# A change to a kernel

A Trainium2 kernel in Tile. Each change is traced through the code before it is run; then its result is given, and at the end why.

## The inputs

From the reference program:

~~~python
D_MODEL = 2048
BATCH = 1
SEQ = 256
DEPTH = 1
MEM_LEN = 256
N_BRANCH = 4
MIX_WIDTH = D_MODEL // 4
NSA_HEAD_DIM = 64
NSA_HEADS = MIX_WIDTH // NSA_HEAD_DIM
NSA_KV_GROUPS = 2
NSA_GQA = NSA_HEADS // NSA_KV_GROUPS
NSA_N_BRANCH = 3
NSA_CMP_LEN = 32
NSA_CMP_STRIDE = 16
NSA_SEL_BLOCK = 64
NSA_N_SEL = 16
NSA_WINDOW = 512
NSA_Q_BLOCK = 128
NSA_FORCE_SCORE = 1e6
HGRN_HEAD_DIM = 128
HGRN_HEADS = MIX_WIDTH // HGRN_HEAD_DIM
HGRN_CHUNK = 64
HGRN_F_MIN = 1e-6
POOL_WINDOWS = (2, 4, 8, 16)
POOL_GROUPS = 4
POOL_GROUP_DIM = MIX_WIDTH // POOL_GROUPS
SG_CHUNK = 128
SG_HEADS = 4
SG_HEAD_DIM = MIX_WIDTH // SG_HEADS
X_HEADS = 4
X_HEAD_DIM = 128
X_WIDTH = X_HEADS * X_HEAD_DIM
D_FF = 5632
CONV_WIDTH = 3
LN_EPS = 1e-5
NEG_INF = -1e30
DEEPNORM_ALPHA = (2 * DEPTH) ** 0.25
DEEPNORM_BETA = (8 * DEPTH) ** -0.25
W_IN_COLS = sum(IN_SPLITS)
kernel_name = 'hybrid_nsa_hgrn2_pool_sgu_deepnorm'
~~~

The reference program's inputs, by name, type and shape:

~~~text
x: float32 [1, 256, 2048]
mem: float32 [1, 256, 2048]
w_in: float32 [1, 2048, 13080]
nsa_cmp_pos: float32 [1, 2, 32, 64]
nsa_cmp_w: float32 [1, 2, 32, 64, 64]
hgrn_lb_logits: float32 [1, 512]
hgrn_norm_g: float32 [1, 512]
pool_w: float32 [1, 4, 128, 128]
pool_scale: float32 [1, 512]
sg_ln_g: float32 [1, 512]
sg_ln_b: float32 [1, 512]
sg_w: float32 [1, 4, 128, 128]
sg_b: float32 [1, 4, 128]
w_branch: float32 [1, 4, 512, 2048]
w_mix_out: float32 [1, 2048, 2048]
ln_mix_g: float32 [1, 2048]
ln_mix_b: float32 [1, 2048]
mem_ln_g: float32 [2048]
mem_ln_b: float32 [2048]
xattn_q: float32 [1, 2048, 512]
xattn_k: float32 [1, 2048, 512]
xattn_v: float32 [1, 2048, 512]
xattn_o: float32 [1, 512, 2048]
ln_x_g: float32 [1, 2048]
ln_x_b: float32 [1, 2048]
ffn_in: float32 [1, 2048, 11264]
ffn_conv_w: float32 [1, 3, 5632]
ffn_conv_b: float32 [1, 5632]
ffn_out: float32 [1, 5632, 2048]
ln_ffn_g: float32 [1, 2048]
ln_ffn_b: float32 [1, 2048]
~~~

## The kernel

This version passes the check below. Parts that the changes do not touch are left out, as marked.

~~~python
from contextlib import ExitStack
import numpy as np
import concourse.bass as bass
import concourse.tile as tile
from concourse import mybir
from concourse._compat import with_exitstack
F32 = mybir.dt.float32
F32R = mybir.dt.float32r
AF = mybir.ActivationFunctionType
ALU = mybir.AluOpType
AX = mybir.AxisListType
P = 128
T = 256
D = 2048
FF = 5632
EPS = 1e-5
ALPHA = 2.0 ** 0.25
NEG = -1e32
C_ID = 0
C_D0 = 128
C_D1 = 256
C_DC = 512
C_RM = 544
C_EPS = 545
C_MEMG = 546
C_MEMB = 562
C_MIXG = 578
C_MIXB = 594
C_LXG = 610
C_LXB = 626
C_PSC = 642
C_CW = 646
C_CB = 778
C_POS = 822
C_SEL = 886
C_END = 1014
LEVELS = (64, 32, 16, 8, 4, 2, 1)
CH_F, CH_Q, CH_I, CH_G = "hf", "hq", "hi", "hg"
@with_exitstack
def trunk_kernel(ctx: ExitStack, tc: tile.TileContext, A, out: bass.AP):
    nc = tc.nc
    ctx.enter_context(tc.manual_schedule())
    p_raw = ctx.enter_context(tc.tile_pool(name="raw", bufs=3))
    p_wh = ctx.enter_context(tc.tile_pool(name="wh", bufs=4))
    p_wl = ctx.enter_context(tc.tile_pool(name="wl", bufs=4))
    p_g = ctx.enter_context(tc.tile_pool(name="g", bufs=32))
    p_h = ctx.enter_context(tc.tile_pool(name="h", bufs=8))
    p_c = ctx.enter_context(tc.tile_pool(name="c", bufs=1))
    p_s = ctx.enter_context(tc.tile_pool(name="s", bufs=8))
    p_mm = ctx.enter_context(tc.tile_pool(name="mm", bufs=4, space=bass.MemoryType.PSUM))
    p_sd = ctx.enter_context(tc.tile_pool(name="sd", bufs=4, space=bass.MemoryType.PSUM))
    uid = [0]
    def nm(s):
        uid[0] += 1
        return f"{s}_{uid[0]}"
    def g_tile(shape, dt=F32, s="g"):
        return p_g.tile(shape, dt, tag="g", name=nm(s))
    def h_tile(shape, dt=F32, s="h"):
        return p_h.tile(shape, dt, tag="h", name=nm(s))
    def s_tile(n, s="s"):
        return p_s.tile([P, n], F32, tag=f"s{n}", name=nm(s))
    def mm_ps(s="mm"):
        return p_mm.tile([P, 512], F32, tag="mm", name=nm(s))
    def sd_ps(s="sd"):
        return p_sd.tile([P, 512], F32, tag="sd", name=nm(s))
    def rf(ap):
        return ap.bitcast(F32)
    V, S, G, PE = nc.vector, nc.scalar, nc.gpsimd, nc.tensor
    def split(h_out, l_out, src):
        S.copy(h_out, src)
        V.tensor_sub(l_out, src, rf(h_out))
    units = A["units"]
    st = {"dma": 0, "prep": 0}
    raws = {}
    preps = {}
    xraw = []
    XT = []
    def issue_x(k0, n):
        r = xraw[k0 // 4]
        nc.sync.dma_start(r[:, k0 % 4:k0 % 4 + n, :], A["xT"][:, k0:k0 + n, :])
    def issue_dma():
        u = st["dma"]
        if u >= len(units):
            return
        src, n = units[u]
        if u < 4:
            xraw.append(g_tile([P, 4, T], s="xtraw"))
        r = p_raw.tile([P, 4, n], F32, tag="raw", name=nm("raw"))
        rr = r.rearrange("p a n -> p (a n)")
        if u == 0:
            issue_x(0, 1)
            for q in range(4):
                nc.sync.dma_start(rr[:, q * n:(q + 1) * n], src[:, q * n:(q + 1) * n])
                if q < 3:
                    issue_x(q + 1, 1)
        else:
            if u < 4:
                issue_x(4 * u, 4)
            nc.sync.dma_start(rr, src)
        raws[u] = r
        st["dma"] += 1
    deep = 290
    spill = {i for i in range(8, deep) if i % 3 == 2}
    def prep_one():
        i = st["prep"]
        u, hh = divmod(i, 2)
        if u >= len(units):
            return
        while st["dma"] <= u:
            issue_dma()
        n = units[u][1]
        r = raws[u]
        if i in spill:
            wh, wl = g_tile([P, 2, n], F32R, s="wh"), g_tile([P, 2, n], F32R, s="wl")
        else:
            wh = p_wh.tile([P, 2, n], F32R, tag="wh", name=nm("wh"))
            wl = p_wl.tile([P, 2, n], F32R, tag="wl", name=nm("wl"))
        if i < 8:
            x2 = g_tile([P, 2, 2, T], F32R, s="xT")
            XT.append(x2)
            step_ = 1 if i < 2 else 2
            for q in range(0, 2, step_):
                split(x2[:, q:q + step_, 0, :], x2[:, q:q + step_, 1, :], xraw[u][:, 2 * hh + q:2 * hh + q + step_, :])
                split(wh[:, q:q + step_, :], wl[:, q:q + step_, :], r[:, 2 * hh + q:2 * hh + q + step_, :])
        else:
            split(wh, wl, r[:, 2 * hh:2 * hh + 2, :])
        preps[i] = (wh, wl)
        st["prep"] += 1
        if hh == 1:
            del raws[u]
            issue_dma()
    cur = [0]
    def next_half(ahead=None):
        i = cur[0]
        cur[0] += 1
        if ahead is None:
            ahead = 4 if 8 <= i < deep - 4 else 2
        prep_to(i + ahead)
        return preps.pop(i)
    def prep_to(i):
        while st["prep"] <= min(i, 2 * len(units) - 1):
            prep_one()
    active = []
    def step():
        for gen in list(active):
            try:
                next(gen)
            except StopIteration:
                active.remove(gen)
    def drain():
        while active:
            step()
    def tm_half(ps, X, hb, nk, w, t):
        wh, wl = w
        n = wh.shape[2]
        for j in range(2):
            first = hb == 0 and j == 0
            last = hb == nk // 2 - 1 and j == 1
            xh = X[hb][:, j, 0, t * P:(t + 1) * P]
            xl = X[hb][:, j, 1, t * P:(t + 1) * P]
            PE.matmul(ps[:, :n], xh, wh[:, j, :], start=first, stop=False)
            PE.matmul(ps[:, :n], xh, wl[:, j, :], start=False, stop=False)
            PE.matmul(ps[:, :n], xl, wh[:, j, :], start=False, stop=last)
    def skewed(parts, evac, ahead=0):
        base = cur[0]
        ws = []
        for t in range(2):
            for k, (ps, X, hb, nk, ev) in enumerate(parts):
                if t == 0:
                    ws.append(next_half(min(2, len(parts) - 1 - k) if not ahead else ahead))
                tm_half(ps[t], X, hb, nk, ws[k], t)
                if ev is not None:
                    evac(ps[t], ev, t)
                if t == 1 and not ahead:
                    prep_to(base + len(parts) + k)
                step()
    def chunk_tm(X, nk, evac):
        ps = [mm_ps(), mm_ps()]
        for hb in range(nk // 2):
            w = next_half()
            for t in range(2):
                tm_half(ps[t], X, hb, nk, w, t)
            if hb == nk // 2 - 1:
                evac(ps)
            step()
    def chunk_fm(X, nk, evac, alloc=None):
        ps = [(alloc or mm_ps)() for _ in range(4)]
        for hb in range(nk // 2):
            wh, wl = next_half()
            for c in range(4):
                for j in range(2):
                    first = hb == 0 and j == 0
                    last = hb == nk // 2 - 1 and j == 1
                    x2 = X[hb][:, j, :, :].rearrange("p a t -> p (a t)")
                    if first:
                        PE.matmul(ps[c], wh[:, j, c * P:(c + 1) * P], x2, start=True, stop=False)
                    PE.matmul(ps[c][:, :T], wl[:, j, c * P:(c + 1) * P], X[hb][:, j, 0, :], start=False, stop=False)
                    if not first:
                        PE.matmul(ps[c], wh[:, j, c * P:(c + 1) * P], x2, start=False, stop=last)
            if hb == nk // 2 - 1:
                evac(ps)
            step()
    def fm_sum(dst, ps, scale=1.0, shape=None):
        tmp = h_tile([P, T], s="fmt")
        S.activation(tmp, ps[:, T:], AF.Copy, scale=scale)
        src, t2 = ps[:, :T], tmp[:, :]
        if shape is not None:
            src, t2 = shape(src), shape(t2)
        V.scalar_tensor_tensor(dst, src, scale, t2, op0=ALU.mult, op1=ALU.add)
    cst = p_c.tile([P, C_END], F32, tag="cst", name="cst")
    ident = cst[:, C_ID:C_ID + P]
    eps = cst[:, C_EPS:C_EPS + 1]
    def consts():
        while st["dma"] < 4:
            yield
        nc.sync.dma_start(cst, A["cst"])
    def load(name, shape, s, pool=g_tile):
        t_ = pool(shape, s=s)
        G.dma_start(t_, A[name])
        return t_
    def load_row(name, n, s, pool=h_tile):
        t_ = pool([P, n], s=s)
        G.dma_start(t_, A[name].partition_broadcast(P))
        return t_
    BR = {}
    def br_alloc(n):
        BR[n] = [g_tile([P, 2, 2, T], F32R, s=f"br{n}") for _ in range(2)]
    done = set()
    hg = {}
    def hg_f(ps):
        fs = g_tile([P, 2, 512], s="hgf")
        for t in range(2):
            S.activation(fs[:, t, :], ps[t], AF.Sigmoid)
        hg["f"] = fs
    def hg_q(ps):
        hg["qk"] = [g_tile([P, 4, 2, P], s="qk") for _ in range(2)]
        for h in range(4):
            tmp = h_tile([P, T], s="fmt")
            S.copy(tmp, ps[h][:, T:])
            for t in range(2):
                V.tensor_add(hg["qk"][t][:, h, 1, :], ps[h][:, t * P:(t + 1) * P], tmp[:, t * P:(t + 1) * P])
        hg["q_ok"] = True
    def hg_i(ps):
        iv = g_tile([P, 2, 512], s="hgi")
        for t in range(2):
            S.copy(iv[:, t, :], ps[t])
        hg["i"] = iv
    def hg_g(ps):
        sg = g_tile([P, 2, 512], s="hgs")
        ng = load_row("norm_g", 512, "ng")
        for t in range(2):
            S.activation(sg[:, t, :], ps[t], AF.Silu)
            V.tensor_mul(sg[:, t, :], sg[:, t, :], ng)
        hg["sg"] = sg
    def hgrn():
        while st["dma"] < 5:
            yield
        lg = h_tile([P, 512], s="lg")
        nc.sync.dma_start(lg, A["lb_logits"].partition_broadcast(P))
        lbt = h_tile([P, 512], s="lb")
        oml = h_tile([P, 512], s="oml")
        hgm_raw = g_tile([P, 1024], s="hgmr")
        nc.sync.dma_start(hgm_raw, A["hgM"][:, 0:1024])
        hgm_raw2 = h_tile([P, 512], s="hgmr2")
        nc.sync.dma_start(hgm_raw2, A["hgM"][:, 640:1152])
        yield
        V.tensor_sub(lbt, lg, lg)
        S.activation(lbt, lbt, AF.Exp)
        yield
        V.reciprocal(oml, lbt)
        yield
        V.tensor_mul(lbt, lbt, oml)
        V.tensor_sub(lbt, lbt, lbt)
        V.tensor_scalar(oml, lbt, -1.0, 1.0, op0=ALU.mult, op1=ALU.add)
        hgm = g_tile([P, 1024], F32R, s="hgm")
        G.tensor_copy(hgm, hgm_raw)
        hgm2 = h_tile([P, 512], F32R, s="hgm2")
        G.tensor_copy(hgm2, hgm_raw2)
        hmask = load("hgmask", [P, 8, P], "hmask")
        yield
        while "f" not in hg:
            yield
        fs = hg["f"]
        lf = g_tile([P, 2, 512], s="lf")
        for t in range(2):
            f = fs[:, t, :]
            V.tensor_mul(f, f, oml)
            V.tensor_add(f, f, lbt)
            V.tensor_scalar(f, f, 1e-6, None, op0=ALU.max)
            S.activation(lf[:, t, :], f, AF.Ln)
            V.tensor_scalar(f, f, -1.0, 1.0, op0=ALU.mult, op1=ALU.add)
# ... lines 292 to 294 left out
        for t in range(2):
            split(lh[:, t, :], ll[:, t, :], lf[:, t, :])
            yield
        while "q_ok" not in hg:
            yield
        qk = hg["qk"]
# ... lines 301 to 306 left out
        at = {}
        xs = {}
        def stage_a(h, t):
            x = g_tile([P, 8, P], s="X")
            for q in range(2):
                pe = sd_ps()
                for k, w in enumerate((lh, ll)):
                    c0 = t * P + q * 512
                    lhsT = w[:, t, h * P:(h + 1) * P]
                    rhs = hgm[:, c0:c0 + 512] if c0 + 512 <= 1024 else hgm2
                    PE.matmul(pe, lhsT, rhs, start=k == 0, stop=k == 1)
                S.activation(x[:, 4 * q:4 * q + 4, :], pe.rearrange("p (l t) -> p l t", l=4), AF.Exp)
            b = qk[t][:, h, :, :]
            ci, l0 = (0, 1) if t == 0 else (7, 0)
            V.tensor_mul(x[:, ci, :], x[:, ci, :], b[:, t, :])
            for n, m in enumerate(LEVELS):
                v = bass.AP(tensor=b.tensor, offset=b.offset, ap=[list(b.ap[0]), [2 * m, P // (2 * m)], [P + m, 2], [1, m]])
                xv = x[:, l0 + n, :].rearrange("p (b two m) -> p b two m", two=2, m=m)
                V.tensor_tensor(xv, xv, v, op=ALU.mult)
            xs[h, t] = (x, ci, l0)
        def stage_b(h, t):
            x, ci, l0 = xs[h, t]
            pm = g_tile([P, 8, P], s="Pm")
            for q in range(2):
                pp = sd_ps()
                for r in range(4):
                    n = 4 * q + r
                    o = pp[:, r * P:(r + 1) * P]
                    if n < 7:
                        PE.matmul(o, x[:, l0 + n, :], x[:, l0 + n, :], start=True, stop=True)
                    else:
                        PE.matmul(o, qk[t][:, h, 0, :], qk[t][:, h, 1, :], start=True, stop=True)
                V.tensor_mul(pm[:, 4 * q:4 * q + 4, :], pp.rearrange("p (l t) -> p l t", l=4), hmask[:, 4 * q:4 * q + 4, :])
            a = h_tile([P, 3, P], s="At") if t == 0 else at[h]
            at[h] = a
            V.tensor_reduce(out=a[:, t, :], in_=pm.rearrange("p l t -> p t l"), axis=AX.X, op=ALU.add)
            if t == 1:
# ... lines 344 to 347 left out
                del xs[h, 0], xs[h, 1]
        ot = [None, None]
        while "i" not in hg or "sg" not in hg:
            yield
        iv, sg = hg["i"], hg["sg"]
        on = g_tile([P, 2, 512], s="hgo")
        hss = s_tile(8, "hss")
        def stage_c(h):
            a = at[h]
            po = sd_ps()
            hs = slice(h * P, (h + 1) * P)
            PE.matmul(po[:, :P], a[:, 0, :], iv[:, 0, hs], start=True, stop=True)
            PE.matmul(po[:, P:2 * P], a[:, 2, :], iv[:, 0, hs], start=True, stop=False)
            PE.matmul(po[:, P:2 * P], a[:, 1, :], iv[:, 1, hs], start=False, stop=True)
            S.copy(on[:, :, hs], po[:, :2 * P].rearrange("p (t c) -> p t c", t=2))
            sq = h_tile([P, 2, P], s="sq")
            for t in range(2):
                S.activation(sq[:, t, :], on[:, t, hs], AF.Square, accum_out=hss[:, 2 * h + t:2 * h + t + 1])
        its = [(h, t) for h in range(4) for t in range(2)]
        for n, (h, t) in enumerate(its):
            stage_a(h, t)
            yield
            stage_b(h, t)
            if n >= 3 and t == 1:
                stage_c(h - 1)
        yield
# ... lines 374 to 410 left out
    def ns_q(ps):
        qt = g_tile([P, 4, T], s="nq")
        for j in range(4):
            fm_sum(qt[:, j, :], ps[j], scale=0.125)
        ns["q"] = qt
    def ns_v(ps):
        vp = ns["vp"]
        gs = s_tile(48, "gs")
        for t in range(2):
            pv = ps[t][:, :T].rearrange("p (b g e) -> p b g e", b=2, g=2)
            for g in range(2):
                S.copy(vp[:, t, :, g, 64 * g:64 * g + 64], pv[:, :, g, :])
            S.activation(gs[:, 24 * t:24 * t + 24], ps[t][:, T:T + 24], AF.Sigmoid)
        gv = gs[:, 0:24].rearrange("p (j n g) -> p j n g", j=4, n=3)[:, :, 0, :]
        V.tensor_scalar(gv, gv, cst[:, C_RM:C_RM + 1], None, op0=ALU.mult)
        ns["gs"] = gs
    def nsa_pre():
        ns["kb"] = g_tile([P, 2, 2, T], s="kb")
        G.memset(ns["kb"], 0.0)
        yield
        ns["vp"] = g_tile([P, 2, 2, 2, P], s="vp")
        G.memset(ns["vp"], 0.0)
        ns["kcb"] = p_c.tile([P, 2, 16], F32, tag="kcb", name="kcb")
        G.memset(ns["kcb"], 0.0)
        yield
    def nsa():
        while "kc" not in ns:
            yield
        wts = []
# ... lines 440 to 443 left out
        tbs = []
        for kv, nme in enumerate(("kc", "vc")):
            src = ns[nme]
            tb = h_tile([P, 32, 16], s="tb")
            V.memset(tb[:, :, 15:16], 0.0)
            ov = bass.AP(tensor=src.tensor, offset=src.offset, ap=[list(src.ap[0]), [1, 32], [16, 15]])
            pos = cst[:, C_POS + 32 * kv:C_POS + 32 * kv + 32]
            V.tensor_tensor(tb[:, :, 0:15], ov, pos.unsqueeze(2).to_broadcast([P, 32, 15]), op=ALU.add)
# ... lines 452 to 455 left out
        for kv in range(2):
            pc = sd_ps()
            for i in range(4):
                u = 4 * kv + i
                w = wts[u]
                for l in range(8):
                    tv = tbs[kv][:, 8 * i + l, :]
                    first, last = i == 0 and l == 0, i == 3 and l == 7
                    PE.matmul(pc[:16, :P], tv, w[:, l, :], start=first, stop=last)
                if u + 2 < 8:
                    w = g_tile([P, 8, P], s="wc")
# ... lines 467 to 481 left out
        for g in range(2):
            r = slice(64 * g, 64 * g + 64)
            S.copy(kcb[r, g, 0:15], pk[r, 0:15])
        while "q" not in ns or "gs" not in ns:
            yield
        qt, kb, vp, gs = ns["q"], ns["kb"], ns["vp"], ns["gs"]
# ... lines 488 to 518 left out
        def stage_s(j, t):
            n = P * (t + 1)
            dd = cst[:, C_D0:C_D0 + P] if t == 0 else cst[:, C_D1:C_D1 + T]
            sp = g_tile([P, 4, n], s="S")
            mx = s_tile(4, "mx")
            sm = s_tile(4, "sm4")
            lhsT = qt[:, j, t * P:(t + 1) * P]
            for b in range(2 - (t == 0)):
                ps = sd_ps()
                if t == 0:
                    PE.matmul(ps, lhsT, kbv[:, :, 0:P], start=True, stop=True)
                    for g in range(2):
                        V.scalar_tensor_tensor(sp[:, g::2, :], dd.unsqueeze(1).to_broadcast([P, 2, P]), 2.0 ** -(4 * g + j + 1),
                                               ps.rearrange("p (b g s) -> p b g s", b=2, g=2)[:, :, g, :], op0=ALU.mult, op1=ALU.add)
                else:
                    PE.matmul(ps, lhsT, kb[:, b, :, :].rearrange("p g s -> p (g s)"), start=True, stop=True)
                    for g in range(2):
# ... lines 536 to 542 left out
            for n_ in range(4):
                V.tensor_scalar(sp[:, n_, :], sp[:, n_, :], sm[:, n_:n_ + 1], None, op0=ALU.mult)
            pr[j, t] = sp
        pts = {}
        def stage_t(j, t):
            sp = pr.pop((j, t))
            pt_s = g_tile([P, t + 1, 4, P], s="PT")
            for k in range(t + 1):
                pt = sd_ps()
                for n_ in range(4):
                    PE.transpose(pt[:, n_ * P:(n_ + 1) * P], sp[:, n_, k * P:(k + 1) * P], ident)
                if k == 0:
                    S.copy(pt_s[:, k, :, :], pt.rearrange("p (n t) -> p n t", n=4))
                else:
                    V.tensor_copy(pt_s[:, k, :, :], pt.rearrange("p (n t) -> p n t", n=4))
            pts[j, t] = pt_s
# ... lines 559 to 571 left out
        its = [(j, t) for t in range(2) for j in range(4)]
        for n in range(len(its) + 3):
            if n >= 3:
                stage_o(*its[n - 3])
            if 2 <= n < len(its) + 2:
                stage_t(*its[n - 2])
            yield
            if n < len(its):
                stage_s(*its[n])
            yield
        done.add(0)
    pl = {}
    def pl_c(ps):
        c = g_tile([P, 2, 512], s="plc")
        for t in range(2):
            S.copy(c[:, t, :], ps[t])
        pl["c"] = c
    def pool_mix():
# ... lines 590 to 594 left out
        pw = load("pool_w", [P, 4, P], "pw", pool=h_tile)
        while "c" not in pl or 0 not in done:
            yield
        c = pl["c"]
        br_alloc(2)
        yield
        for g in range(4):
# ... lines 602 to 611 left out
            y = h_tile([P, T], s="ply")
            V.tensor_scalar(y, py[:, :T], cst[:, C_PSC + g:C_PSC + g + 1], None, op0=ALU.mult)
            o = BR[2][g // 2]
            split(o[:, g % 2, 0, :], o[:, g % 2, 1, :], y)
# ... lines 616 to 618 left out
    def sg_v(ps):
        v = g_tile([P, 2, 512], s="sgv")
        for t in range(2):
            S.activation(v[:, t, :], ps[t], AF.Gelu_apprx_tanh)
        sgs["v"] = v
    def sg_u(ps):
        u = g_tile([P, 4, T], s="sgu")
        for c in range(4):
            fm_sum(u[:, c, :], ps[c])
        S.activation(u, u, AF.Gelu_apprx_tanh)
        sgs["u"] = u
    def sgu():
        while "v" not in sgs or 0 not in done:
            yield
        lng = load_row("sg_ln_g", 512, "slg")
        lnb = load_row("sg_ln_b", 512, "slb")
        wm = load("sg_wT", [P, 4, P], "wm", pool=h_tile)
        G.affine_select(out=wm, in_=wm, pattern=[[0, 4], [1, P]], compare_op=ALU.is_ge, fill=0.0, base=0, channel_multiplier=-1)
        v = sgs["v"]
        yield
# ... lines 639 to 651 left out
        G.dma_start(sb, A["sg_b"].partition_broadcast(P))
        while "u" not in sgs:
            yield
        u = sgs["u"]
# ... lines 656 to 668 left out
        done.add(3)
    active.append(consts())
    active.append(hgrn())
    chunk_tm(XT, 16, hg_f)
    chunk_fm(XT, 16, hg_q)
    chunk_tm(XT, 16, hg_i)
    active.append(nsa_pre())
    chunk_tm(XT, 16, hg_g)
    chunk_fm(XT, 16, ns_kv)
    active.append(nsa())
    chunk_tm(XT, 16, ns_v)
    chunk_fm(XT, 16, ns_q)
    chunk_tm(XT, 16, sg_v)
    active.append(sgu())
    chunk_fm(XT, 16, sg_u)
    active.append(pool_mix())
    chunk_tm(XT, 16, pl_c)
    MT = []
    def to_fm(tm, dst):
        for t in range(2):
            pt = sd_ps()
            for k in range(4):
                PE.transpose(pt[:, k * P:(k + 1) * P], tm[:, t, k * P:(k + 1) * P], ident)
            for q in range(2):
                o = dst[q]
                split(o[:, :, 0, t * P:(t + 1) * P], o[:, :, 1, t * P:(t + 1) * P],
                      pt[:, q * 256:(q + 1) * 256].rearrange("p (j t) -> p j t", j=2))
            yield
    def merge(dc, m, k, n):
        sig = g_tile([P, 2, 512], s="sig")
        def ev_gate(ps):
            for t in range(2):
                S.activation(sig[:, t, :], ps[t], AF.Sigmoid)
        def ev_y(ps):
            for t in range(2):
                if k == 0:
                    V.tensor_mul(m[:, t, :], ps[t], sig[:, t, :])
                else:
                    V.tensor_mul(sig[:, t, :], ps[t], sig[:, t, :])
                    V.tensor_add(m[:, t, :], m[:, t, :], sig[:, t, :])
        chunk_tm(XT, 16, ev_gate)
        while n not in done:
            step()
        chunk_tm(BR[n], 4, ev_y)
    for dc in range(4):
        m = g_tile([P, 2, 512], s="m")
        for k, n in enumerate((1, 0, 2, 3)):
            merge(dc, m, k, n)
        dst = [g_tile([P, 2, 2, T], F32R, s="mT") for _ in range(2)]
        MT += dst
        active.append(to_fm(m, dst))
    drain()
    def ln_stats(stt, t):
        mv = s_tile(2, "mv")
        V.bn_aggr(mv, stt[:, t, :, :].rearrange("p a b -> p (a b)"))
        rs = s_tile(1, "rs")
        S.activation(rs, mv[:, 1:2], AF.Sqrt, bias=eps)
        V.reciprocal(rs, rs)
        nmr = s_tile(1, "nmr")
        V.tensor_scalar(nmr, mv[:, 0:1], rs, -1.0, op0=ALU.mult, op1=ALU.mult)
        return rs, nmr, mv
    def fm_ln(z, stt, cg, cb, dst):
        for t in range(2):
            rs, nmr, _ = ln_stats(stt, t)
            S.activation(z[0][:, t, :], z[0][:, t, :], AF.Identity, bias=nmr, scale=rs)
            yield
            for n in range(4):
                if n < 3:
                    S.activation(z[n + 1][:, t, :], z[n + 1][:, t, :], AF.Identity, bias=nmr, scale=rs)
                pt = sd_ps()
                for k in range(4):
                    PE.transpose(pt[:, k * P:(k + 1) * P], z[n][:, t, k * P:(k + 1) * P], ident)
                yield
                affine_split(pt, n, t, cg, cb, dst)
                yield
    def tm_ln(z, stt, t, cg, cb, dst, wait):
        rs, nmr, _ = ln_stats(stt, t)
        def norm(n):
            zz = z[n][:, t, :]
            S.activation(zz, zz, AF.Identity, bias=nmr, scale=rs)
        norm(0)
        for _ in range(wait):
            yield
        for n in range(4):
            if n < 3:
                norm(n + 1)
            pt = sd_ps()
            for k in range(4):
                PE.transpose(pt[:, k * P:(k + 1) * P], z[n][:, t, k * P:(k + 1) * P], ident)
            affine_split(pt, n, t, cg, cb, dst)
            yield
    def affine_split(pt, n, t, cg, cb, dst):
        full = h_tile([P, 4, P], s="lnf")
        for k in range(4):
            c = 4 * n + k
            S.activation(full[:, k, :], pt[:, k * P:(k + 1) * P], AF.Identity, bias=cst[:, cb + c:cb + c + 1], scale=cst[:, cg + c:cg + c + 1])
        for q in range(2):
            o = dst[2 * n + q]
            split(o[:, :, 0, t * P:(t + 1) * P], o[:, :, 1, t * P:(t + 1) * P], full[:, 2 * q:2 * q + 2, :])
    def tm_affine(z, i):
        gg, bb = load_gain(i)
        yield
        for t in range(2):
            for n in range(4):
                h, r = divmod(n, 2)
                zz = z[n][:, t, :]
                G.tensor_mul(zz, zz, gg[h][:, 512 * r:512 * r + 512])
                G.tensor_add(zz, zz, bb[h][:, 512 * r:512 * r + 512])
                yield
    def load_gain(i):
        res = []
        for k in range(2):
            row = []
            for h in range(2):
                t_ = g_tile([P, 1024], s="gain")
                G.dma_start(t_, A["lnv"][2 * i + k, 1024 * h:1024 * h + 1024].partition_broadcast(P))
                row.append(t_)
            res.append(row)
        return res
    def new_x(k, s):
        return [g_tile([P, 2, 2, T], F32R, s=s) for _ in range(k)]
    MEMT = []
    def mem_gen():
        mt = []
        stt = s_tile(48, "stt")
        stv = stt.rearrange("p (t n s) -> p t n s", t=2, n=4)
        for n in range(4):
            t_ = g_tile([P, 2, 512], s="mem")
            G.dma_start(t_, A["memr"][n])
            mt.append(t_)
        yield
        yield
        for n in range(4):
            for t in range(2):
                V.bn_stats(stv[:, t, n, :], mt[n][:, t, :])
            yield
        MEMT.extend(new_x(8, "memT"))
        yield from fm_ln(mt, stv, C_MEMG, C_MEMB, MEMT)
    def residual(z, stv, done_t):
        def ev(ps, n, t):
            V.scalar_tensor_tensor(z[n][:, t, :], z[n][:, t, :], ALPHA, ps, op0=ALU.mult, op1=ALU.add)
            V.bn_stats(stv[:, t, n, :], z[n][:, t, :])
            if n == 3:
                done_t(t)
        return ev
    def residual_chunks(X, nk, z, stv, done_t, ahead=0):
        ev = residual(z, stv, done_t)
        nh = nk // 2
        todo = [(n, hb) for n in range(4) for hb in range(nh)]
        banks = {}
        for n, hb in todo[:-4]:
            if hb == 0:
                banks[n] = [mm_ps(), mm_ps()]
            w = next_half()
            for t in range(2):
                tm_half(banks[n][t], X, hb, nk, w, t)
            if hb == nh - 1:
                for t in range(2):
                    ev(banks[n][t], n, t)
            step()
        for n, hb in todo[-4:]:
            if n not in banks:
                banks[n] = [mm_ps(), mm_ps()]
        skewed([(banks[n], X, hb, nk, n if hb == nh - 1 else None) for n, hb in todo[-4:]], ev, ahead)
    def new_stats():
        stt = s_tile(48, "stt")
        return stt.rearrange("p (t n s) -> p t n s", t=2, n=4)
    z = []
    for n in range(4):
        t_ = g_tile([P, 2, 512], s="xr")
        G.dma_start(t_, A["xr"][n])
        z.append(t_)
    active.append(mem_gen())
    stv = new_stats()
    X1 = []
    def ln1(t):
        if t == 0:
            X1.extend(new_x(8, "x1T"))
        active.append(tm_ln(z, stv, t, C_MIXG, C_MIXB, X1, (5, 5)[t]))
    residual_chunks(MT, 16, z, stv, ln1)
    kt = g_tile([P, 4, T], s="kT")
    qx = g_tile([P, 4, T], s="qxT")
    def ev_to(dst):
        def ev(ps):
            for h in range(4):
                fm_sum(dst[:, h, :], ps[h])
        return ev
    def v_half(lo, hi):
        for hb in range(lo, hi):
            w = next_half()
            for t in range(2):
                tm_half(psv[t], MEMT, hb, 16, w, t)
            if hb == 7:
                vx = g_tile([P, 2, 512], s="vx")
                for t in range(2):
                    S.copy(vx[:, t, :], psv[t])
                va["v"] = vx
            step()
    chunk_fm(MEMT, 16, ev_to(kt))
    psv = [sd_ps(), sd_ps()]
    v_half(0, 4)
    drain()
    active.append(tm_affine(z, 0))
    chunk_fm(X1, 16, ev_to(qx))
    va = {}
    OX = new_x(2, "oxT")
    xscale = 128.0 ** -0.5
    def xattn():
        pps = []
        for t in range(2):
            pr = g_tile([P, 4, T], s="xP")
            mx = s_tile(4, "mx")
            sm = s_tile(4, "sm4")
            for q in range(2):
                sp = sd_ps()
                for r in range(2):
                    h = 2 * q + r
                    PE.matmul(sp[:, r * T:(r + 1) * T], qx[:, h, t * P:(t + 1) * P], kt[:, h, :], start=True, stop=True)
                V.tensor_reduce(out=mx[:, 2 * q:2 * q + 2], in_=sp.rearrange("p (r m) -> p r m", r=2), axis=AX.X, op=ALU.max)
                V.tensor_scalar(mx[:, 2 * q:2 * q + 2], mx[:, 2 * q:2 * q + 2], -xscale, None, op0=ALU.mult)
                for r in range(2):
                    h = 2 * q + r
                    S.activation(pr[:, h, :], sp[:, r * T:(r + 1) * T], AF.Exp, bias=mx[:, h:h + 1], scale=xscale, accum_out=sm[:, h:h + 1])
            V.reciprocal(sm, sm)
            for h in range(4):
                V.tensor_scalar(pr[:, h, :], pr[:, h, :], sm[:, h:h + 1], None, op0=ALU.mult)
            pps.append(pr)
            yield
        pvs = []
        for t in range(2):
            pr = pps[t]
            pt_s = g_tile([P, 2, 4, P], s="xPT")
            for k in range(2):
                pt = sd_ps()
                for h in range(4):
                    PE.transpose(pt[:, h * P:(h + 1) * P], pr[:, h, k * P:(k + 1) * P], ident)
                S.copy(pt_s[:, k, :, :], pt.rearrange("p (h t) -> p h t", h=4))
            pvs.append(pt_s)
            yield
        while "v" not in va:
            yield
        vx = va["v"]
        for t in range(2):
            po = sd_ps()
            for h in range(4):
                for k in range(2):
                    PE.matmul(po[:, h * P:(h + 1) * P], vx[:, k, h * P:(h + 1) * P], pvs[t][:, k, h, :], start=k == 0, stop=k == 1)
            for q in range(2):
                o = OX[q]
                split(o[:, :, 0, t * P:(t + 1) * P], o[:, :, 1, t * P:(t + 1) * P],
                      po[:, q * 256:(q + 1) * 256].rearrange("p (j t) -> p j t", j=2))
            yield
    active.append(xattn())
    v_half(4, 8)
    stv2 = new_stats()
    drain()
    X2 = []
    def ln2(t):
        if t == 0:
            X2.extend(new_x(8, "x2T"))
        active.append(tm_ln(z, stv2, t, C_LXG, C_LXB, X2, (4, 4)[t]))
    first = cur[0] + 4
    spill.update(range(first, first + 4))
    residual_chunks(OX, 4, z, stv2, ln2, ahead=4)
    UT = {}
    def ffn_gate(ps, c, gall):
        for k in range(4):
            f = 4 * c + k
            gt = h_tile([P, T + 2], s="gt")
            G.memset(gt[:, 0:2], 0.0)
            fm_sum(gt[:, 2:], ps[k])
            yield
            ac = h_tile([P, T], s="ac")
            cw = C_CW + 3 * f
            V.tensor_scalar(ac, gt[:, 0:T], cst[:, cw:cw + 1], cst[:, C_CB + f:C_CB + f + 1], op0=ALU.mult, op1=ALU.add)
            V.scalar_tensor_tensor(ac, gt[:, 1:T + 1], cst[:, cw + 1:cw + 2], ac, op0=ALU.mult, op1=ALU.add)
            V.scalar_tensor_tensor(ac, gt[:, 2:T + 2], cst[:, cw + 2:cw + 3], ac, op0=ALU.mult, op1=ALU.add)
            S.activation(gall[:, k, :], ac, AF.Silu)
            yield
    def ffn_up(ps, c, gall):
        for k in range(4):
            f = 4 * c + k
            u = h_tile([P, T], s="uf")
            fm_sum(u, ps[k])
            yield
            V.tensor_mul(u, u, gall[:, k, :])
            o = ut(f)
            split(o[:, f % 2, 0, :], o[:, f % 2, 1, :], u)
            yield
    def ut(f):
        if f // 2 not in UT:
            UT[f // 2] = g_tile([P, 2, 2, T], F32R, s="uT")
        return UT[f // 2]
    def ffn(c):
        gall = g_tile([P, 4, T], s="gall")
        chunk_fm(X2, 16, lambda ps: active.append(ffn_gate(ps, c, gall)))
        chunk_fm(X2, 16, lambda ps: active.append(ffn_up(ps, c, gall)), alloc=sd_ps)
    def up_first(up, gall):
        ps = [mm_ps(), mm_ps()]
        skewed([(ps, X2, hb, 16, None) for hb in range(4)], None)
        for hb in range(4, 8):
            w = next_half()
            for t in range(2):
                tm_half(ps[t], X2, hb, 16, w, t)
                if hb == 7:
                    S.copy(up[:, t, :], ps[t])
            step()
        def rest():
            yield
            for k in range(4):
                pt = mm_ps()
                for t in range(2):
                    PE.transpose(pt[:, t * P:(t + 1) * P], up[:, t, k * P:(k + 1) * P], ident)
                S.copy(upT[:, k, :], pt[:, :T])
                yield
            while not fin:
                yield
            for k in range(4):
                V.tensor_mul(upT[:, k, :], upT[:, k, :], gall[:, k, :])
                o = ut(k)
                split(o[:, k % 2, 0, :], o[:, k % 2, 1, :], upT[:, k, :])
                yield
        fin = []
        upT = g_tile([P, 4, T], s="upT")
        active.append(rest())
        def gate0(ps):
            def go():
                yield from ffn_gate(ps, 0, gall)
                fin.append(1)
            active.append(go())
        chunk_fm(X2, 16, gate0, alloc=sd_ps)
    up_first(g_tile([P, 2, 512], s="up0"), g_tile([P, 4, T], s="gall"))
    def save():
        yield from tm_affine(z, 1)
        for n in range(4):
            nc.sync.dma_start(A["x2"][n], z[n])
    active.append(save())
    for c in range(1, 11):
        ffn(c)
    z = []
    for n in range(4):
        t_ = g_tile([P, 2, 512], s="xr2")
        G.dma_start(t_, A["x2"][n])
        z.append(t_)
    gain3 = load_gain(2)
    stv3 = new_stats()
    def ln3(t):
        def go():
            rs, nmr, mv = ln_stats(stv3, t)
            for n in range(4):
                h, r = divmod(n, 2)
                zz = z[n][:, t, :]
                gg, bb = (gain3[k][h][:, 512 * r:512 * r + 512] for k in range(2))
                if n == 0:
                    V.scalar_tensor_tensor(zz, zz, mv[:, 0:1], gg, op0=ALU.subtract, op1=ALU.mult)
                    V.scalar_tensor_tensor(zz, zz, rs, bb, op0=ALU.mult, op1=ALU.add)
                else:
                    S.activation(zz, zz, AF.Identity, bias=nmr, scale=rs)
                    e = G if n == 2 else V
                    e.tensor_mul(zz, zz, gg)
                    e.tensor_add(zz, zz, bb)
                nc.sync.dma_start(out[t * P:(t + 1) * P, n * 512:(n + 1) * 512], zz)
                if t == 0:
                    yield
        active.append(go())
    residual_chunks(UT, 44, z, stv3, ln3)
    drain()
def _shape_constants():
    p = np.arange(P)
    s = np.arange(T)
    c = np.zeros((P, C_MEMG), np.float32)
    c[:, C_ID:C_ID + P] = np.eye(P)
    d0 = p[:, None] - s[None, :P]
    c[:, C_D0:C_D0 + P] = np.where(d0 >= 0, -d0, NEG)
    d1 = P + p[:, None] - s[None, :]
    c[:, C_D1:C_D1 + T] = np.where(d1 >= 0, -d1, NEG)
    for t in range(2):
        dc = P * t + p[:, None] - (16 * np.arange(15)[None, :] + 31)
        c[:, C_DC + 16 * t:C_DC + 16 * t + 15] = np.where(dc >= 0, -dc, NEG)
        c[:, C_DC + 16 * t + 15] = NEG
    c[:, C_RM] = p >= 31
    c[:, C_EPS] = EPS
    hm = np.zeros((P, 9, P), np.float32)
    u, t = p[:, None], p[None, :]
    hm[:, 0] = u > t
    hm[:, 8] = u <= t
    mask = np.zeros((P, 8, P), np.float32)
    for n, m in enumerate(LEVELS):
        mid = t // (2 * m) * (2 * m) + m
        right = t >= mid
        hm[:, 1 + n] = np.where(right, (u >= mid) & (u <= t), (u > t) & (u < mid))
        mask[:, n] = (u // (2 * m) == t // (2 * m)) & (u % (2 * m) < m) & (t % (2 * m) >= m)
    mask[:, 7] = u == t
    band = np.zeros((P, 4, 384), np.float32)
    full = np.arange(T)
    for g, w in enumerate((2, 4, 8, 16)):
        src, dst = full[:, None], full[None, :]
        cnt = np.minimum(dst + 1, w).astype(np.float32)
        b = np.where((src <= dst) & (src > dst - w), np.float32(1.0) / cnt, 0.0).astype(np.float32)
        b = b - (src == dst)
        band[:, g, :T] = b[:P, :]
        band[:, g, T:] = b[P:, P:]
    vm = np.zeros((P, 4, P), np.float32)
    for j in range(4):
        for g in range(2):
            r = j * 32 + g * 16
            vm[r:r + 15, j, g * 64:g * 64 + 64] = 1.0
    return c, hm.reshape(P, 1152), mask, band, vm
def _units(w, cols):
    k = w.shape[0]
    return np.ascontiguousarray(w[:, cols].reshape(k // 512, 4, P, -1).transpose(0, 2, 1, 3))
def _layout(i):
    L = {}
# ... lines 1082 to 1086 left out
    def blk(o):
        return np.arange(o, o + 512)
    seq = []
    for cols in (blk(b0 + 512), blk(b0), blk(b0 + 1024), blk(b0 + 1536), np.concatenate([kv[0], kv[1], kv[2], kv[4]])):
# ... lines 1091 to 1096 left out
    for dc in range(4):
        for n in (1, 0, 2, 3):
            seq.append(_units(w_in, blk(m0 + n * D + dc * 512)))
            w = wb[n][arows] if n == 0 else wb[n]
            seq.append(_units(w, blk(dc * 512)))
    for n in range(4):
# ... lines 1103 to 1109 left out
    for c in range(11):
        pair = [_units(fi, blk(c * 512)), _units(fi, blk(FF + c * 512))]
        seq += pair if c else pair[::-1]
    for n in range(4):
        seq.append(_units(i["ffn_out"][0], blk(n * 512)))
# ... lines 1115 to 1120 left out
    sel[:16] = np.tile(np.eye(16, dtype=np.float32), 8)
    def pv(a):
        return a.reshape(-1, P).T
    cw = i["ffn_conv_w"][0].reshape(3, 44, P).transpose(2, 1, 0).reshape(P, 132)
    pos = i["nsa_cmp_pos"][0]
# ... lines 1126 to 1142 left out
    L["lnv"] = np.stack([i["ln_mix_g"][0], i["ln_mix_b"][0], i["ln_x_g"][0], i["ln_x_b"][0], i["ln_ffn_g"][0], i["ln_ffn_b"][0]])
    return {k: np.ascontiguousarray(v) for k, v in L.items()}
def _unit_list(A):
    u = [(A["wa"][k], 512) for k in range(A["wa"].shape[0])]
    return u[:20] + [(A["wv"][k], 280) for k in range(4)] + u[20:]
def kernel(**inputs):
    import concourse.bacc as _bacc
# ... lines 1150 to 1154 left out
    for name, a in lay.items():
        arrays[f"in_{name}"] = a
        A[name] = nc.dram_tensor(f"in_{name}", a.shape, mybir.dt.from_np(a.dtype), kind="ExternalInput").ap()
    A["units"] = _unit_list(A)
    A["x2"] = nc.dram_tensor("x2_scratch", (4, P, 2, 512), F32, kind="Internal").ap()
    out = nc.dram_tensor("out_0", (T, D), F32, kind="ExternalOutput").ap()
    with _tile.TileContext(nc) as tc:
        trunk_kernel(tc, A, out)
    r = _run(nc, [arrays], core_ids=[0])
    return r.results[0]["out_0"].reshape(1, T, D)
~~~

## The check

Each version is built for the chip and then run in the instruction-level simulator with its race detector on. The run must end, and the outputs must be finite and agree with the reference within bounds. A version can fail by a data race, a semaphore race, a deadlock, NaN or inf, wrong values, a read of memory that it has not written, or a refusal by the build. The simulator fills memory that was never written with NaN and refuses most reads of bytes that still belong to an earlier tile. Tile gives a tile its slot at its first write; tiles of one tag take their slots in the order in which the code first writes them, while other ready work may be reordered; a deadlock over slots is found when the kernel is built.

## Change 1, to the kernel above

~~~diff
--- before.py
+++ after.py
@@ -34,6 +34,13 @@
 C_POS = 822
 C_SEL = 886
 C_END = 1014
+def PLAN(v0):
+    t = [5, 6, 7, 8] + [10, 11] + [12, 12, 12, 13, 13, 14] + [15, 15, 16, 17, 17, 18]
+    return {v0 + i: v0 + a for i, a in enumerate(t)}
+def PLAN2(v0):
+    return {v0 + 6 + i: v0 + 14 for i in range(6)}
+FS = 6
+WAIT2 = (5, 5)
 LEVELS = (64, 32, 16, 8, 4, 2, 1)
 CH_F, CH_Q, CH_I, CH_G = "hf", "hq", "hi", "hg"
 @with_exitstack
@@ -101,6 +108,7 @@
         st["dma"] += 1
     deep = 290
     spill = {i for i in range(8, deep) if i % 3 == 2}
+    plan, plan2 = {}, {}
     def prep_one():
         i = st["prep"]
         u, hh = divmod(i, 2)
@@ -135,7 +143,7 @@
         cur[0] += 1
         if ahead is None:
             ahead = 4 if 8 <= i < deep - 4 else 2
-        prep_to(i + ahead)
+        prep_to(plan.get(i, i + ahead))
         return preps.pop(i)
     def prep_to(i):
         while st["prep"] <= min(i, 2 * len(units) - 1):
@@ -161,18 +169,22 @@
             PE.matmul(ps[:, :n], xh, wh[:, j, :], start=first, stop=False)
             PE.matmul(ps[:, :n], xh, wl[:, j, :], start=False, stop=False)
             PE.matmul(ps[:, :n], xl, wh[:, j, :], start=False, stop=last)
-    def skewed(parts, evac, ahead=0):
+    def skewed(parts, evac, keep=None):
         base = cur[0]
         ws = []
         for t in range(2):
-            for k, (ps, X, hb, nk, ev) in enumerate(parts):
+            ps = keep[t] if keep else None
+            for k, (X, hb, nk, ev) in enumerate(parts):
                 if t == 0:
-                    ws.append(next_half(min(2, len(parts) - 1 - k) if not ahead else ahead))
-                tm_half(ps[t], X, hb, nk, ws[k], t)
+                    ws.append(next_half())
+                if ps is None:
+                    ps = mm_ps()
+                tm_half(ps, X, hb, nk, ws[k], t)
                 if ev is not None:
-                    evac(ps[t], ev, t)
-                if t == 1 and not ahead:
-                    prep_to(base + len(parts) + k)
+                    evac(ps, ev, t)
+                    ps = None
+                if t == 1:
+                    prep_to(plan2.get(base + k, base + len(parts) + k))
                 step()
     def chunk_tm(X, nk, evac):
         ps = [mm_ps(), mm_ps()]
@@ -811,25 +823,23 @@
             if n == 3:
                 done_t(t)
         return ev
-    def residual_chunks(X, nk, z, stv, done_t, ahead=0):
+    def residual_chunks(X, nk, z, stv, done_t, skew=4):
         ev = residual(z, stv, done_t)
         nh = nk // 2
         todo = [(n, hb) for n in range(4) for hb in range(nh)]
-        banks = {}
-        for n, hb in todo[:-4]:
+        ps = None
+        for n, hb in todo[:-skew]:
             if hb == 0:
-                banks[n] = [mm_ps(), mm_ps()]
+                ps = [mm_ps(), mm_ps()]
             w = next_half()
             for t in range(2):
-                tm_half(banks[n][t], X, hb, nk, w, t)
+                tm_half(ps[t], X, hb, nk, w, t)
             if hb == nh - 1:
                 for t in range(2):
-                    ev(banks[n][t], n, t)
+                    ev(ps[t], n, t)
+                ps = None
             step()
-        for n, hb in todo[-4:]:
-            if n not in banks:
-                banks[n] = [mm_ps(), mm_ps()]
-        skewed([(banks[n], X, hb, nk, n if hb == nh - 1 else None) for n, hb in todo[-4:]], ev, ahead)
+        skewed([(X, hb, nk, n if hb == nh - 1 else None) for n, hb in todo[-skew:]], ev, ps)
     def new_stats():
         stt = s_tile(48, "stt")
         return stt.rearrange("p (t n s) -> p t n s", t=2, n=4)
@@ -918,6 +928,11 @@
                 split(o[:, :, 0, t * P:(t + 1) * P], o[:, :, 1, t * P:(t + 1) * P],
                       po[:, q * 256:(q + 1) * 256].rearrange("p (j t) -> p j t", j=2))
             yield
+    v0 = cur[0]
+    o0, f0 = v0 + 4, v0 + 12
+    spill.update(list(range(o0 + 2, o0 + 8)) + [f0, f0 + 1])
+    plan.update(PLAN(v0))
+    plan2.update(PLAN2(v0))
     active.append(xattn())
     v_half(4, 8)
     stv2 = new_stats()
@@ -926,10 +941,8 @@
     def ln2(t):
         if t == 0:
             X2.extend(new_x(8, "x2T"))
-        active.append(tm_ln(z, stv2, t, C_LXG, C_LXB, X2, (4, 4)[t]))
-    first = cur[0] + 4
-    spill.update(range(first, first + 4))
-    residual_chunks(OX, 4, z, stv2, ln2, ahead=4)
+        active.append(tm_ln(z, stv2, t, C_LXG, C_LXB, X2, WAIT2[t]))
+    residual_chunks(OX, 4, z, stv2, ln2, skew=6)
     UT = {}
     def ffn_gate(ps, c, gall):
         for k in range(4):
@@ -965,8 +978,8 @@
         chunk_fm(X2, 16, lambda ps: active.append(ffn_up(ps, c, gall)), alloc=sd_ps)
     def up_first(up, gall):
         ps = [mm_ps(), mm_ps()]
-        skewed([(ps, X2, hb, 16, None) for hb in range(4)], None)
-        for hb in range(4, 8):
+        skewed([(X2, hb, 16, None) for hb in range(FS)], None, ps)
+        for hb in range(FS, 8):
             w = next_half()
             for t in range(2):
                 tm_half(ps[t], X2, hb, 16, w, t)
~~~

### Trace

1. Hunks in order.
 - PLAN, PLAN2: index tables for weight preparation; FS, WAIT2: constants, for the skewed halves and the wait; no memory.
 - `plan, plan2`: empty dicts in the trunk.
 - `next_half`: target becomes `plan.get(i, i + ahead)`; touches tags `wh`, `wl` (4 slots each) and spilled tiles of `g` (32 slots).
 - `skewed`: one PSUM bank per (t, chunk), taken lazily or from `keep`; the cap `min(2, len(parts)-1-k)` is gone.
 - `residual_chunks`: `skew` argument; `ps` handed over as `keep`.
 - Before `xattn`: `v0`, new spill indices, plans filled.
 - `ln2`: wait goes from 4 to 5; OX residual skew goes from 4 to 6.
 - `up_first`: six skewed halves instead of four.

2. Value of v0. Ten XT chunks give 80 halves. Merge is 16 × (8 + 2) = 160, giving 240. The MT residual is 32 (272), `kt` 8 (280), `v_half(0, 4)` 4 (284), `qx` 8 (292). So v0 = 292. The base spill set ends below 290. New spills are o0+2..o0+7 = 298..303 and f0, f0+1 = 304, 305. The last call before v0, i = 291, uses ahead 2, so 293 is the highest index prepared; no new spill index was prepared too early.

3. PSUM banks in `skewed`. OX residual: `todo[:-6]` is (0,0), (0,1); hb 1 evacuates and sets `ps = None`, so `keep` is None. The six parts are chunks 1, 2, 3 with two halves each. Per t there are three banks, each taken at hb 0 (`start` set there by `first`) and dropped after `evac`. The tag `mm` has 4 slots, and each evacuation is traced before the fourth next bank is needed. MT: `todo[:-4]` stops at chunk 3, hb 3, so `ps` is live and `keep[t]` continues the same accumulation. UT: chunk 3 stops at hb 17 and is kept likewise. `up_first` passes both banks and continues them at hb 6, 7. Every tile is one full bank, and a bank has one group open, which suits the has_written rule on the Trainium skill's "PSUM — Partial Sum Buffer" page. This closes.

4. MT residual, now at default ahead 4: i = 268..271 prepare to 272, 273, 274, 275. Spilled by `i % 3 == 2`: 269, 272, 275. In `wh`: 268, 270, 271, 273, then 274 as a fifth before any t = 1 read. Does 274 close a cycle? It needs the release of 268, last read by PE at t = 1, k = 0. That read needs MT, already complete, and a kept bank. PE work in between is k = 2, 3 at t = 0, with weights 270 and 271 already split. `mem_gen` needs about 25 resumptions and has had 28, so no transpose of it stands between. `tm_ln` transposes come only after its waits. PE reaches 268 without anything behind the copy of 274 on ScalarE or VectorE. Only a stall follows.

5. `v_half(4, 8)`: i = 292 prepares to 297, so 292..297 are six unspilled tiles for four slots. Tile 296 waits for PE reading 292, whose operands are complete. Tile 297 waits for 293; before it PE runs the first `xattn` score matmuls for t = 0, into two `sd` banks beside the two held by `psv`, from `qx` and `kt`, all written earlier. Again a stall rather than a cycle, provided PE work can proceed past the waiting copy.

6. OX residual: i = 296, 297 prepare to 302, 303. The skewed calls 298..303 prepare to 304, 304, 304, 305, 305, 306. At the end of t = 0, spilled tiles 298..305 hold 16 `g` slots, with z 4 and OX 2: 22 of 32. X2 tiles are first written later, as spilled ones are released. Tile 306 is the only live `wh` tile. This has room.

7. `up_first` skewed, base 304. Calls 304..309 prepare to 307, 307, 308, 309, 309, 310. Tiles 304, 305 are spilled; 306, 307, 308, 309 fill all four `wh` slots at k = 3. At k = 5, `next_half` prepares 310 (table entry 18) before `tm_half` of k = 5 at t = 0. No `wh` tile has had its t = 1 read. The earliest release is 306, at t = 1, k = 2. Does that matmul depend on ScalarE work behind `S.copy` of 310?

8. `tm_ln` for t = 1 is appended at the last OX part and resumed there once (#1). Its wait is 5, so #5 reaches the fifth yield and #6 runs n = 0. `up_first` steps at t = 0: k0 #2, k1 #3, k2 #4, k3 #5, k4 #6 (n = 0: X2[0], X2[1]), k5 #7 (n = 1: X2[2], X2[3]). Step #7 is traced after the preparation of 310. At t = 1, k = 2 reads `X[hb][:, j, 0, t * P:(t + 1) * P]`, which is X2[2] for t = 1, written by `split` (`S.copy`, `V.tensor_sub`) in step #7.

9. The chain: ScalarE copy into 310 waits for a `wh` slot; the first slot is freed by PE's t = 1 read of 306; that read waits for X2[2] at t = 1; its activations and copies stand after the copy into 310 on ScalarE. `manual_schedule()` is entered at the top. The Trainium skill page on PSUM gives the ScalarE queue as strict FIFO, so in code order this is a closed cycle. `V.tensor_sub` into 310's `wl` repeats it on VectorE.

10. Could the order break it? With the former wait of 4, n = 1 would run at #6, before 310. With wait 5 it does not. The former cap stopped preparation at base + 3 during t = 0; that guard is removed. The only escape is a scheduler that hoists step #7's ScalarE and VectorE work over the blocked copy; those are tiles of other tags, and the printed code does not show what manual scheduling permits.

11. Remaining reads. X2 for t = 0: n = 0 at #6 and n = 1 at #7 fall inside the OX t = 1 pass, n = 2 at up k0, n = 3 at k1; k4 reads X2[4] afterwards. X2 for t = 1: n = 2 at t = 1 k0, n = 3 at k1; hb 6 comes later. Each is written in code before it is read. `v0` is set before `v_half(4, 8)`, so no plan key is missed. The unseen hgrn, nsa and layout lines are not altered.

12. Weighing: accumulation and read order close. The slot cycle at half 310 is fixed by the code order and should be found at build; steps 4 and 5 also exceed four live tiles and would already stop a builder that takes all instructions in strict code order. The remaining doubt is reordering on ScalarE. The forecast is a deadlock over `wh`/`wl` slots.

Verdict before the run: it deadlocks (chance of passing: 30 in 100).

### Result

The version deadlocked.

~~~text
DeadlockException: Deadlock detected!
Tile wh_1325_7514 (needed by I-7516, InstTensorCopy from kernel.py::77) is waiting for a slot of tag 'wh' of pool 'wh' (bufs=4); all of that tag's slots are held by wh_1284_7309, wh_1311_7424, wh_1318_7471, wh_1320_7481.
Tile raw_1345_7628 (needed by I-7629, InstDMACopy from kernel.py::106) is waiting for a slot of tag 'raw' of pool 'raw' (bufs=3); all of that tag's slots are held by raw_1322_7485, raw_1333_7570, raw_1340_7606.
If the tiles on a line above must be live at the same time, raise bufs= for their tag or give some of them another tag.
  line 1174, in kernel: with _tile.TileContext(nc) as tc:
~~~

## Why change 1 failed

Another version passed the same check. Against the failing version:

~~~diff
--- before.py
+++ after.py
@@ -35,10 +35,11 @@
 C_SEL = 886
 C_END = 1014
 def PLAN(v0):
-    t = [5, 6, 7, 8] + [10, 11] + [12, 12, 12, 13, 13, 14] + [15, 15, 16, 17, 17, 18]
+    t = [3, 5, 7, 9] + [11, 12] + [13, 13, 14, 15, 15, 15] + [16, 16, 17, 17, 17, 17]
     return {v0 + i: v0 + a for i, a in enumerate(t)}
 def PLAN2(v0):
-    return {v0 + 6 + i: v0 + 14 for i in range(6)}
+    t = [15, 15, 15, 15, 15, 15, 17, 17, 18, 19, 20, 21]
+    return {v0 + 6 + i: v0 + a for i, a in enumerate(t)}
 FS = 6
 WAIT2 = (5, 5)
 LEVELS = (64, 32, 16, 8, 4, 2, 1)
@@ -930,7 +931,7 @@
             yield
     v0 = cur[0]
     o0, f0 = v0 + 4, v0 + 12
-    spill.update(list(range(o0 + 2, o0 + 8)) + [f0, f0 + 1])
+    spill.update([o0 + 1, o0 + 3, o0 + 5, o0 + 6, o0 + 7, f0, f0 + 1])
     plan.update(PLAN(v0))
     plan2.update(PLAN2(v0))
     active.append(xattn())
~~~

The name counter in the code places the message's tiles. `wh_1284`, `wh_1311`, `wh_1318` and `wh_1320` are halves 306 to 309, and `wh_1325` is half 310.

With v0 = 292, PLAN's last six entries `[15, 15, 16, 17, 17, 18]` make `next_half` prepare 310 at call 309, in `up_first`'s sixth skewed part at t = 0. All four `wh` slots are then held until a t = 1 read. The first release is 306, at t = 1, k = 2. That matmul reads X2[2] for t = 1, which the second `tm_ln` writes in its seventh resumption, traced after the preparation of 310.

`S.copy(h_out, src)` into 310 (the named InstTensorCopy, line 77 of the changed file) therefore blocks ScalarE ahead of the work that frees its slot. The `raw` line is likely downstream, since stalled splits release no raw tile.

The deciding rule is that under `manual_schedule()` an instruction cannot pass a slot-blocked one on its engine. FIFO comes from the skill page; the message does not state the builder's order, but the deadlock agrees with it.

The repair ends PLAN with `[16, 16, 17, 17, 17, 17]`, so t = 0 stops at 309. PLAN2's new entries `17, 17, 18` prepare 310 only after 306's t = 1 matmuls. This cures the cycle. `WAIT2 = (5, 5)` stays in the passing version and is harmless there.

On a chip. The build stops while the instructions are being ordered, so no program exists and nothing reaches a chip.

The trace in hindsight. The forecast was right. Steps 7 to 9 decided it: four `wh` slots filled by 306 to 309, 310 prepared at k = 5, and X2[2] for t = 1 written only in resumption #7. Recounting the names drawn between those halves gives distances of 27, 7, 2 and 5, exactly those between 1284, 1311, 1318, 1320 and 1325. 

The result settles step 10's doubt: no reordering rescued ScalarE. It also settles the worry in steps 4 and 5: the build got past more than four live tiles there, because PE's releasing reads did not depend on the blocked copies. The reservation in step 12 about a strictly code-ordered builder did not apply. No deciding step rested on left-out lines.

To carry over. When weight preparation is moved earlier in a two-pass skewed loop, count the tiles whose last read lies in the second pass. If the next one exceeds `bufs`, check whether the first releasing matmul needs an operand produced on the same engine after the blocked copy.
